# A change to a kernel

A Trainium2 kernel in Tile for eight cores. Each change is traced through the code before it is run; then its result is given, and at the end why.

## The inputs

From the reference program:

~~~python
D_MODEL = 2048
BATCH = 1
SEQ = 256
DEPTH = 2
N_EVEN = (DEPTH + 1) // 2
N_ODD = DEPTH // 2
EPS = 1e-6
D_FF = 4 * D_MODEL
GROUP_DIM = 128
D_A = D_MODEL // 2
D_B = D_MODEL - D_A
N_A_GROUPS = D_A // GROUP_DIM
CHUNK = 128
CONV_WIDTH = 31
D_AB_IN = 2 * D_A + 2 * D_B
N_HEADS = 16
Q_RANK = 512
KV_RANK = 512
NOPE_DIM = 128
ROPE_DIM = 64
V_DIM = 128
QK_DIM = NOPE_DIM + ROPE_DIM
D_MLA_IN = Q_RANK + KV_RANK + ROPE_DIM
ROPE_THETA = 10000.0
Q_BLOCK = 128
ATTN_SCALE = QK_DIM ** -0.5
kernel_name = "hybrid_sgu_conv_mla_adaln_trunk"
_drawn_inputs = setup_float32
def setup_float32(seed: int = 0) -> dict:
    key = jax.random.key(0)
    ks = jax.random.split(key, 32)
    f = jnp.float32
    nrm = lambda k, shp, sc: jax.random.normal(k, shp, f) * sc
    d = D_MODEL
    return {
        "x": nrm(ks[0], (BATCH, SEQ, d), 1.0),
        "c": nrm(ks[1], (BATCH, d), 1.0),
        "norm1_g": 1.0 + nrm(ks[2], (DEPTH, d), 0.02),
        "norm2_g": 1.0 + nrm(ks[3], (DEPTH, d), 0.02),
        "ada_w": nrm(ks[4], (DEPTH, d, 6 * d), 0.5 * d ** -0.5),
        "ada_b": nrm(ks[5], (DEPTH, 6 * d), 0.01),
        "mlp_w1": nrm(ks[6], (DEPTH, d, D_FF), d ** -0.5),
        "mlp_w2": nrm(ks[7], (DEPTH, D_FF, d), D_FF ** -0.5),
        "ab_w_in": nrm(ks[8], (N_EVEN, d, D_AB_IN), d ** -0.5),
        "sgu_norm_g": 1.0 + nrm(ks[9], (N_EVEN, N_A_GROUPS, GROUP_DIM), 0.02),
        "sgu_w": nrm(ks[10], (N_EVEN, N_A_GROUPS, CHUNK, CHUNK), CHUNK ** -0.5),
        "sgu_b": 1.0 + nrm(ks[11], (N_EVEN, N_A_GROUPS, CHUNK), 0.02),
        "conv_w": nrm(ks[12], (N_EVEN, CONV_WIDTH, D_B), CONV_WIDTH ** -0.5),
        "conv_b": nrm(ks[13], (N_EVEN, D_B), 0.01),
        "conv_ln_g": 1.0 + nrm(ks[14], (N_EVEN, D_B), 0.02),
        "conv_ln_b": nrm(ks[15], (N_EVEN, D_B), 0.01),
        "ab_w_out": nrm(ks[16], (N_EVEN, D_A + D_B, d), (D_A + D_B) ** -0.5),
        "mla_w_in": nrm(ks[17], (N_ODD, d, D_MLA_IN), d ** -0.5),
        "mla_q_norm_g": 1.0 + nrm(ks[18], (N_ODD, Q_RANK), 0.02),
        "mla_kv_norm_g": 1.0 + nrm(ks[19], (N_ODD, KV_RANK), 0.02),
        "mla_w_uq": nrm(ks[20], (N_ODD, Q_RANK, N_HEADS * QK_DIM), Q_RANK ** -0.5),
        "mla_w_ukv": nrm(ks[21], (N_ODD, KV_RANK, N_HEADS * (NOPE_DIM + V_DIM)), KV_RANK ** -0.5),
        "mla_q_head_g": 1.0 + nrm(ks[22], (N_ODD, QK_DIM), 0.02),
        "mla_k_head_g": 1.0 + nrm(ks[23], (N_ODD, QK_DIM), 0.02),
        "mla_w_out": nrm(ks[24], (N_ODD, N_HEADS * V_DIM, d), (N_HEADS * V_DIM) ** -0.5),
    }
def setup_float32(seed=0):
    import zlib
    import numpy as np
    out = dict(_drawn_inputs(seed))
    spreads = {}
    factors = {'norm1_g': 8.0,
     'norm2_g': 4.595,
     'sgu_norm_g': 24.179,
     'sgu_b': 8.0,
     'conv_b': 64.0,
     'conv_ln_g': 64.0,
     'conv_ln_b': 64.0,
     'mla_q_norm_g': 30.126,
     'mla_kv_norm_g': 34.966,
     'mla_q_head_g': 31.25,
     'mla_k_head_g': 27.158}
    for name, (base, spread) in spreads.items():
        noise = np.random.default_rng([zlib.crc32(name.encode()), seed]).standard_normal(out[name].shape)
        drawn = base * np.exp(spread * noise) if base else spread * noise
        out[name] = __import__('jax').numpy.asarray(drawn.astype(out[name].dtype))
    for name, factor in factors.items():
        out[name] = (out[name] * factor).astype(out[name].dtype)
    return out
def setup_inputs():
    return {k: jnp.asarray(v).astype(jnp.bfloat16) for k, v in setup_float32(0).items()}
~~~

## The kernel

This version passes the check below. Parts that the changes do not touch are left out, as marked.

~~~python
import numpy as np
import concourse.bass as bass
from concourse import mybir
T = ("core_a", "core_b", "hbm")
G = [list(range(8))]
F32 = mybir.dt.float32
F16 = mybir.dt.float16
BF = mybir.dt.bfloat16
FR = mybir.dt.float32r
AF = mybir.ActivationFunctionType
OP = mybir.AluOpType
AX = mybir.AxisListType
# ... lines 13 to 18 stand in the diff
        "norm1_g": (None, T),
        "norm2_g": (None, T),
        "mlp_w1": (None, None, T),
        "mlp_w2": (None, T, None),
        "sgu_norm_g": (None, T, None),
        "sgu_w": (None, T, None, None),
        "sgu_b": (None, T, None),
        "conv_w": (None, None, T),
        "conv_b": (None, T),
        "conv_ln_g": (None, T),
        "conv_ln_b": (None, T),
        "mla_w_in": (None, T, None),
# ... lines 31 to 43 left out
def _body(tc, ins, outs, es):
    nc = tc.nc
    ins = {k: v[tuple(slice(None) for _ in v.shape)] for k, v in ins.items()}
    out = outs[0]
    dve, act, pool, pe, sp = nc.vector, nc.scalar, nc.gpsimd, nc.tensor, nc.sync
    cpool = es.enter_context(tc.sbuf_pool(name="const", bufs=1))
    wp = es.enter_context(tc.sbuf_pool(name="wts", bufs=1))
    ap_ = es.enter_context(tc.sbuf_pool(name="acts", bufs=2))
    psp = es.enter_context(tc.psum_pool(name="psp", bufs=8))
    def acc(shape):
        return psp.tile(shape, F32, name="acc", tag="ps")
    def sm(shape, dt=F32):
        return psp.tile(shape, dt, name="sm", tag="ps")
    wdmas = []
    depth = [4]
    def wload(dst, src):
        d = sp.dma_start(out=dst, in_=src)
# ... lines 61 to 65 left out
        wdmas.append(d)
    pid = sp.partition_id()
    pida = act.partition_id()
    cin = cpool.tile([128, 16], BF, name="cin")
    act.dma_start(out=cin[:], in_=ins["c"][0].rearrange("(p k) -> p k", k=16))
    xin = cpool.tile([128, 2, 256], BF, name="xin")
    act.dma_start(out=xin[:], in_=ins["x"][0].rearrange("(h t) f -> t h f", t=128))
    rowa = cpool.tile([32, 128], BF, name="rowa")
# ... lines 74 to 79 left out
    rowb = cpool.tile([35, 128], BF, name="rowb")
    rowc = cpool.tile([12, 128], BF, name="rowc")
    vc = cpool.tile([128, 13], F32, name="vc")
    sguw = cpool.tile([128, 128], BF, name="sguw")
    sgub = cpool.tile([128, 128], BF, name="sgub")
# ... lines 85 to 101 left out
    def small_loads_mla():
        pool.dma_start(out=rowc[0:4, :], in_=ins["mla_q_norm_g"][0].rearrange("(m p) -> m p", p=128))
        pool.dma_start(out=rowc[4:8, :], in_=ins["mla_kv_norm_g"][0].rearrange("(m p) -> m p", p=128))
        pool.dma_start(out=rowc[8:9, 0:64], in_=ins["mla_k_head_g"][:, 128:192])
        pool.dma_start(out=rowc[8:9, 64:128], in_=ins["mla_k_head_g"][:, 128:192])
        pool.dma_start(out=rowc[9:10, :], in_=ins["mla_q_head_g"][:, 0:128])
        pool.dma_start(out=rowc[10:11, :], in_=ins["mla_k_head_g"][:, 0:128])
        pool.dma_start(out=rowc[11:12, 0:64], in_=ins["mla_q_head_g"][:, 128:192])
        pool.dma_start(out=rowc[11:12, 64:128], in_=ins["mla_q_head_g"][:, 128:192])
# ... lines 111 to 113 left out
    def load_ada(l, c):
        t = wp.tile([128, 16, 256], BF, name="ada", tag="ada", bufs=4)
        for k in range(0, 16, 4):
            wload(t[:, k:k + 4, :], ada_src[l][:, k:k + 4, bass.ds(pid * 256 + c * 2048, 256)])
        return t
    diag2 = [wp.tile([128, 16, 128], BF, name="diag", tag="w2", bufs=8) for _ in range(2)]
    adat = {}
    for c in (1, 0):
        adat[0, c] = load_ada(0, c)
    abin = {}
    absrc = ins["ab_w_in"][0].rearrange("(k p) (c f) -> p k c f", p=128, c=4)
    for c in (1, 0):
        for k in range(0, 16, 4):
            if k % 8 == 0:
                t = wp.tile([128, 8, 2, 128], BF, name="abin", tag="abin", bufs=4)
# ... lines 129 to 133 left out
    adat[0, 2] = load_ada(0, 2)
    about = []
    for i in range(2):
        t = wp.tile([128, 2048], BF, name="about", tag="about", bufs=2)
# ... lines 138 to 140 left out
        about.append(t)
    for c in (4, 3):
        adat[0, c] = load_ada(0, c)
    def load_w1(l):
        ts = []
        src = ins["mlp_w1"][l].rearrange("(k p) f -> p k f", p=128)
        for k in range(16):
            t = wp.tile([128, 1024], BF, name="w1", tag="w1", bufs=16)
            wload(t[:], src[:, k, :])
            ts.append(t)
        return ts
    def load_w2(l):
        ts = []
        src = ins["mlp_w2"][l].rearrange("(k p) f -> p k f", p=128)
        for k in range(8):
            t = wp.tile([128, 2048], BF, name="w2", tag="w2", bufs=8)
            for q in range(2):
                wload(t[:, q * 1024:(q + 1) * 1024], src[:, k, q * 1024:(q + 1) * 1024])
# ... lines 159 to 164 stand in the diff
    pool.memset(idb[:], 0.0)
    pool.affine_select(out=idb[:], in_=idb[:], compare_op=OP.not_equal, fill=1.0, base=0,
                       pattern=[[-1, 128]], channel_multiplier=1)
    pool.tensor_copy(out=id16[:], in_=idb[:])
    pool.tensor_copy(out=id32[:], in_=idb[:])
    ones32 = cpool.tile([128, 128], F32, name="ones32")
    dve.memset(ones32[:], 1.0)
    onesr = cpool.tile([128, 128], FR, name="onesr")
    dve.tensor_copy(out=onesr[:], in_=ones32[:])
    onesb = cpool.tile([128, 128], BF, name="onesb")
    dve.memset(onesb[:], 1.0)
    lnc = cpool.tile([128, 1], F32, name="lnc")
    dve.memset(lnc[:], 1.0 / 1024)
    o128 = cpool.tile([128, 128], BF, name="o128")
    dve.tensor_scalar(out=o128[:], in0=ones32[:], scalar1=1.0 / 128, scalar2=None, op0=OP.mult)
    o512 = cpool.tile([128, 128], BF, name="o512")
    dve.tensor_scalar(out=o512[:], in0=ones32[:], scalar1=1.0 / 512, scalar2=None, op0=OP.mult)
    ob64 = cpool.tile([128, 128], BF, name="ob64")
# ... lines 183 to 192 left out
    maskb = cpool.tile([128, 128], BF, name="maskb")
# ... lines 194 to 196 left out
    perm = cpool.tile([128, 128], FR, name="perm")
    for q in range(4):
        s = q ^ 1
        pool.tensor_copy(out=perm[:, q * 32:(q + 1) * 32], in_=id32[:, s * 32:(s + 1) * 32])
    act.preload_act_table_set("gelu_apprx_tanh_and_others")
    cth = cpool.tile([128, 16], F32, name="cth")
    act.activation(out=cth[:], in_=cin[:], func=AF.Tanh, scale=0.5)
# ... lines 204 to 206 left out
    cact = cpool.tile([128, 16], F16, name="cact")
    dve.scalar_tensor_tensor(out=cact[:], in0=cth[:], scalar=1.0, in1=ch[:], op0=OP.add, op1=OP.mult)
    vps = sm([128, 32], BF)
    pe.transpose(vps[:], rowa[:], idb[0:32, 0:32])
    va = cpool.tile([128, 32], F32, name="va")
    dve.tensor_copy(out=va[:], in_=vps[:])
    xT = []
    for h in range(2):
        ps = sm([128, 2, 128], BF)
        for j in range(2):
            pe.transpose(ps[:, j, :], xin[:, h, j * 128:(j + 1) * 128], idb[:])
        t = cpool.tile([128, 2, 128], F32, name=f"xT{h}")
        dve.tensor_copy(out=t[:], in_=ps[:])
        xT.append(t)
    def diag(k):
        return diag2[k // 16][:, k % 16, :]
    wst = cpool.tile([128, 128], BF, name="wst")
    vb = cpool.tile([128, 35], F32, name="vb")
    lnh = cpool.tile([128, 2], F32, name="lnh")
    def ab_consts():
        vps2 = sm([128, 35], BF)
        pe.transpose(vps2[:], rowb[:], idb[0:35, 0:35])
        dve.tensor_copy(out=vb[:], in_=vps2[:])
        wps = sm([128, 128], BF)
        pe.transpose(wps[:], sguw[:], idb[:])
        return wps
    def ab_diag(wps):
        for k in range(31):
            if k % 2 == 0:
                act.activation(out=diag(k), in_=idb[:], func=AF.Copy, scale=vb[:, k:k + 1])
            else:
                dve.tensor_scalar(out=diag(k), in0=idb[:], scalar1=vb[:, k:k + 1], scalar2=None, op0=OP.mult)
# ... lines 239 to 242 left out
    ybuf = cpool.tile([128, 30 + 256], F16, name="ybuf")
    dve.memset(ybuf[:, 0:30], 0.0)
    mod = [cpool.tile([128, 12], F32, name=f"mod{l}") for l in range(2)]
    der = [cpool.tile([128, 12], F32, name=f"der{l}") for l in range(2)]
    shc = [cpool.tile([128, 4], F16, name=f"shc{l}") for l in range(2)]
    def ada(l, c):
        wt = adat[l, c]
        ps = sm([128, 2])
        for j in range(2):
            for k in range(16):
                pe.matmul(ps[:, j:j + 1], lhsT=wt[:, k, j * 128:(j + 1) * 128], rhs=cact[:, k:k + 1],
                          start=(k == 0), stop=(k == 15))
        o = 8 + l * 12 + c * 2
        m = mod[l][:, c * 2:c * 2 + 2]
        dve.tensor_tensor(out=m, in0=ps[:], in1=va[:, o:o + 2], op=OP.add)
        if c in (1, 4):
            g = (0 if c == 1 else 4) + l * 2
            d = der[l][:, c * 2:c * 2 + 2]
            dve.scalar_tensor_tensor(out=d, in0=m, scalar=1.0, in1=va[:, g:g + 2], op0=OP.add, op1=OP.mult)
            dve.tensor_scalar(out=d, in0=d, scalar1=XS, scalar2=None, op0=OP.mult)
        elif c in (0, 3):
            q = 0 if c == 0 else 2
            dve.tensor_copy(out=shc[l][:, q:q + 2], in_=m)
        elif c == 5:
            dve.tensor_scalar(out=der[l][:, 10:12], in0=m, scalar1=64.0, scalar2=None, op0=OP.mult)
    def gs(l, n):
        return der[l][:, 2:4] if n == 1 else der[l][:, 8:10]
    def shf(l, n):
        return shc[l][:, 0:2] if n == 1 else shc[l][:, 2:4]
    def allgather(h, dst, src, pat):
        with tc.collective(replica_groups=G, shared_outs=[dst], sems=1, stream=f"s{h}") as cc:
            inc = cc.remote_dma_broadcast_einops(dst.bitcast(mybir.dt.uint16), src.bitcast(mybir.dt.uint16), remote_sem=cc.sems[0], repeat=pat)
            cc.wait_inc(cc.sems[0], inc, acquire=[dst])
    def alltoall(h, dst, src, pat):
        with tc.collective(replica_groups=G, shared_outs=[dst], sems=1, stream=f"s{h}") as cc:
            inc = cc.remote_dma_broadcast_einops(dst.bitcast(mybir.dt.uint16), src.bitcast(mybir.dt.uint16), remote_sem=cc.sems[0], rearrange=pat)
            cc.wait_inc(cc.sems[0], inc, acquire=[dst])
    pay = []
    for h in range(2):
        t = cpool.tile([128, 262], F16, name=f"pay{h}")
        dve.memset(t[:], 0.0)
        pay.append(t)
    def squares(h):
        sq = ap_.tile([128, 2, 128], BF, name="sq", tag="t5", bufs=9)
        act.activation(out=sq[:], in_=xT[h][:], func=AF.Square)
        return sq
    def stats(h):
        sq = squares(h)
        ps = sm([128, 1])
        for j in range(2):
            pe.matmul(ps[:], lhsT=sq[:, j, :], rhs=onesb[:, 0:1], start=(j == 0), stop=(j == 1))
        act.copy(out=pay[h][:, 260:262].bitcast(F32), in_=ps[:])
    def payload_shift(l, n):
        dve.tensor_copy(out=pay[0][:, 0:260].rearrange("p (j c) -> p j c", c=130)[:, :, 128:129],
                        in_=shf(l, n).unsqueeze(2))
    def payload(h, l, n):
        x = xT[h]
# ... lines 300 to 305 left out
    def gather_h(h):
        r = ap_.tile([128, 8, 262], F16, name="hg", tag="hg")
        allgather(h, r[:], pay[h][:], "R p f -> S p R f")
        return r
    def rstd_diag(r):
        st = ap_.tile([128, 4], F32, name="st", tag="st")
        dve.tensor_reduce(out=st[:, 0:1], in_=r[:, :, 260:262].bitcast(F32).rearrange("p r o -> p (r o)"),
                          axis=AX.X, op=OP.add)
        rs = rstd_col(st, 1.0 / 2048)
        dg = ap_.tile([128, 128], FR, name="dg", tag="t5", bufs=9)
        dve.tensor_scalar(out=dg[:], in0=id32[:], scalar1=rs, scalar2=1.0 / XS, op0=OP.mult, op1=OP.mult)
        return dg
    def rstd_bc(dg):
        ps = sm([128, 128])
        pe.matmul(ps[:], lhsT=onesr[:], rhs=dg[:], start=True, stop=True)
        rb = ap_.tile([128, 128], F32, name="rb", tag="rb")
        act.copy(out=rb[:], in_=ps[:])
        return rb
    def rstd_col(st, scale):
        dve.tensor_scalar(out=st[:, 1:2], in0=st[:, 0:1], scalar1=scale, scalar2=EPS, op0=OP.mult, op1=OP.add)
        pool.tensor_tensor(out=st[:, 2:3], in0=st[:, 1:2], in1=mhalf[:, 0:1], op=OP.pow)
        return st[:, 2:3]
    def bc(ap2, n, at=1):
        return ap2.unsqueeze(at).to_broadcast((ap2.shape[0], n, ap2.shape[1]) if at == 1 else (ap2.shape[0], ap2.shape[1], n))
    def kt(r, k):
        return r[:, k // 2, (k % 2) * 130:(k % 2) * 130 + 129]
    def out_proj(h, lhs, rhs, nk, kouter=False):
        y = ap_.tile([128, 16, 128], F16, name="yo", tag="yo")
        banks = {}
        order = [(b, k) for k in range(nk) for b in range(4)] if kouter else [(b, k) for b in range(4) for k in range(nk)]
        for b, k in order:
            if k == 0:
                banks[b] = acc([128, 4, 128])
            for d in range(4):
                dd = b * 4 + d
# ... lines 341 to 347 stand in the diff
            if b % 2 == 0:
                act.copy(out=y[:, b * 4:(b + 1) * 4, :], in_=banks[b][:])
            else:
                dve.tensor_copy(out=y[:, b * 4:(b + 1) * 4, :], in_=banks[b][:])
        r = ap_.tile([128, 8, 2, 128], F16, name="yr", tag="yr", bufs=3)
        alltoall(h, r[:], y[:], "R p (S j) t -> S p R j t")
        yr[h] = r
        yield
    yr = [None, None]
    def resid(h, r, gate):
        ps = sm([128, 2, 128])
        for R in range(8):
            pe.matmul(ps[:], lhsT=id16[:], rhs=r[:, R], start=(R == 0), stop=(R == 7))
        x = xT[h]
        for j in range(2):
            dve.scalar_tensor_tensor(out=x[:, j, :], in0=ps[:, j, :], scalar=gate[:, j:j + 1], in1=x[:, j, :],
                                     op0=OP.mult, op1=OP.add)
    ab = cpool.tile([128, 2, 2, 128], F16, name="ab")
# ... lines 366 to 372 left out
    def ab_mm(r, h, c):
        bk = acc([128, 2, 129])
        n = 129 if h == 0 else 128
        for k in range(16):
            for m in range(2):
                pe.matmul(bk[:, m, 0:n], lhsT=abin[c, k][:, m, :], rhs=kt(r, k)[:, 0:n],
                          start=(k == 0 and m == 0), stop=(k == 15 and m == 1))
        return bk
    def ab_evac(h, c, b, rb):
        if h == 0:
            act.copy(out=biasab[:, 2 * c:2 * c + 2], in_=b[:, :, 128])
            if c == 1:
                dve.tensor_scalar(out=hbias[:], in0=b[:, 1, 128:129], scalar1=0.5, scalar2=None, op0=OP.mult)
        t = ap_.tile([128, 2, 128], F32, name="abt", tag="t1k", bufs=6)
        dve.tensor_tensor(out=t[:], in0=b[:, :, 0:128], in1=bc(rb[:], 2), op=OP.mult)
        return t
    def ab_glu(h, t):
        sg = ap_.tile([128, 128], F32, name="sg", tag="t5", bufs=9)
        act.activation(out=sg[:], in_=t[:, 1, :], func=AF.Tanh, scale=0.5, bias=hbias[:])
        dve.tensor_scalar(out=sg[:], in0=sg[:], scalar1=0.5, scalar2=0.5, op0=OP.mult, op1=OP.add)
        dve.scalar_tensor_tensor(out=ybuf[:, 30 + h * 128:158 + h * 128], in0=t[:, 0, :], scalar=biasab[:, 2:3],
                                 in1=sg[:], op0=OP.add, op1=OP.mult)
    yc = cpool.tile([128, 2, 2, 128], F32, name="yc")
    def ab_conv(h):
        cps = sm([128, 128])
        for k in range(31):
            pe.matmul(cps[:], lhsT=diag(k), rhs=ybuf[:, h * 128 + k:h * 128 + k + 128], start=(k == 0), stop=(k == 30))
        act.activation(out=yc[:, 0, h], in_=cps[:], func=AF.Identity, bias=vb[:, 32:33])
        act.activation(out=yc[:, 1, h], in_=cps[:], func=AF.Square, bias=vb[:, 32:33])
    def ab_stats():
        sps = sm([128, 4])
# ... lines 404 to 406 left out
        sp_ = ap_.tile([128, 8], F16, name="lnp", tag="lnp")
        dve.tensor_tensor(out=sp_[:].bitcast(F32), in0=sps[:], in1=lneps[:], op=OP.add)
        lr = ap_.tile([128, 8, 8], F16, name="lnr", tag="lnr")
        allgather(0, lr[:], sp_[:], "R p f -> S p R f")
        return lr
    def ab_sgu(h, t):
        uv = ap_.tile([128, 2, 128], F16, name="uv", tag="t5", bufs=9)
        act.activation(out=uv[:, 1, :], in_=t[:, 1, :], func=AF.Gelu_apprx_tanh, bias=biasab[:, 1:2])
        yield
        vp = sm([128, 128], F16)
        pe.transpose(vp[:], uv[:, 1, :], id16[:])
        st = ap_.tile([128, 4], F32, name="st", tag="st")
        vsq = ap_.tile([128, 128], F32, name="vsq", tag="t5", bufs=9)
        act.activation(out=vsq[:], in_=vp[:], func=AF.Square, accum_out=st[:, 0:1])
        act.activation(out=uv[:, 0, :], in_=t[:, 0, :], func=AF.Gelu_apprx_tanh, bias=biasab[:, 0:1])
        rv = rstd_col(st, 1.0 / 128)
        yield
        vn = ap_.tile([128, 128], F16, name="vn", tag="t5", bufs=9)
        dve.tensor_scalar(out=vn[:], in0=vp[:], scalar1=rv, scalar2=None, op0=OP.mult)
        mp = sm([128, 128])
        pe.matmul(mp[:], lhsT=vn[:], rhs=wst[:], start=True, stop=True)
        yield
        mx = ap_.tile([128, 128], F32, name="mx", tag="t5", bufs=9)
        dve.scalar_tensor_tensor(out=mx[:], in0=mp[:], scalar=vb[:, 31:32], in1=sgub[:], op0=OP.mult, op1=OP.add)
        dve.tensor_tensor(out=ab[:, 0, h, :], in0=mx[:], in1=uv[:, 0, :], op=OP.mult)
        yield
    def ab_ln1(lr):
        s4 = ap_.tile([128, 4], F32, name="s4", tag="s4")
        dve.tensor_reduce(out=s4[:], in_=lr[:].bitcast(F32).rearrange("p r s -> p s r"), axis=AX.X, op=OP.add)
# ... lines 436 to 442 left out
    def ab_ln2(h, s4, v):
        dg = ap_.tile([128, 2, 128], FR, name="dg2", tag="t1k", bufs=6)
        dve.tensor_scalar(out=dg[:, 0, :], in0=id32[:], scalar1=v[:, 2 + h:3 + h], scalar2=None, op0=OP.mult)
        dve.tensor_scalar(out=dg[:, 1, :], in0=id32[:], scalar1=v[:, 2 + h:3 + h], scalar2=s4[:, h:h + 1],
                          op0=OP.mult, op1=OP.mult)
        ps = sm([128, 2, 128])
        pe.matmul(ps[:], lhsT=onesr[:], rhs=dg[:], start=True, stop=True)
        return ps
    def ab_ln3(h, ps):
        z = ap_.tile([128, 128], F32, name="z", tag="t5", bufs=9)
        dve.scalar_tensor_tensor(out=z[:], in0=yc[:, 0, h, :], scalar=lnh[:, 0:1], in1=ps[:, 0, :],
                                 op0=OP.mult, op1=OP.mult)
        z2 = ap_.tile([128, 128], F32, name="z2", tag="t5", bufs=9)
        dve.scalar_tensor_tensor(out=z2[:], in0=ps[:, 1, :], scalar=lnh[:, 0:1], in1=z[:],
                                 op0=OP.mult, op1=OP.subtract)
        th = ap_.tile([128, 128], F32, name="th", tag="t5", bufs=9)
        lt = act.activation(out=th[:], in_=z2[:], func=AF.Tanh, scale=-1.0, bias=lnh[:, 1:2])
        z3 = ap_.tile([128, 128], F32, name="z3", tag="t5", bufs=9)
        dve.tensor_scalar(out=z3[:], in0=z2[:], scalar1=-1.0, scalar2=lnh[:, 1:2], op0=OP.mult, op1=OP.add)
        return lt, th, z3
    def ab_ln4(h, th, z3):
# ... lines 464 to 507 stand in the diff
    W9 = 9 * 16
    PW = W9 + 32 + 10
    kT = cpool.tile([128, 2, 256], F16, name="kT")
    krz = cpool.tile([128, 2, 256], F16, name="krz")
    pool.memset(krz[:], 0.0)
    vt = cpool.tile([128, 2, 2, 128], F16, name="vt")
    mbias = cpool.tile([128, 10], F32, name="mbias")
    ln1 = []
    pls, crs = [None, None], [None, None]
    wqr = cpool.tile([128, 4, 128], BF, name="wqr")
    def mla_front(h):
        sq = squares(h)
        p = payload(h, 1, 1)
        yield
        n = 129 if h == 0 else 128
        banks = [acc([128, 3, n]) for _ in range(3)]
        pl = ap_.tile([128, 8, PW], F16, name="pl", tag="pl", bufs=1)
        for b in range(3):
            for q in range(3):
                m = b * 3 + q
                for j in range(2):
                    pe.matmul(banks[b][:, q, :], lhsT=win[j][:, m * 128:(m + 1) * 128],
                              rhs=p[:, j * 130:j * 130 + n], start=(j == 0), stop=(j == 1))
            o = pl[:, :, b * 48:(b + 1) * 48].rearrange("p s (m t) -> p s m t", t=16)
            i = banks[b][:, :, 0:128].rearrange("p m (s t) -> p s m t", t=16)
            (act.copy if b != 1 else dve.tensor_copy)(out=o, in_=i)
        sps = sm([128, 128])
        for j in range(2):
            pe.matmul(sps[:], lhsT=onesb[:], rhs=sq[:, j, :], start=(j == 0), stop=(j == 1))
        dve.tensor_copy(out=pl[:, :, W9:W9 + 32].bitcast(F32), in_=sps[:].rearrange("p (s t) -> p s t", t=16))
        if h == 0:
            for b in range(3):
                dve.tensor_copy(out=pl[:, :, W9 + 32 + b * 3:W9 + 35 + b * 3], in_=bc(banks[b][:, :, 128], 8))
            pool.memset(pl[:, :, PW - 1:PW], 0.0)
        else:
            pool.memset(pl[:, :, W9 + 32:PW], 0.0)
        r = ap_.tile([128, 8, PW], F16, name="plr", tag="yr", bufs=3)
        alltoall(h, r[:], pl[:], "R p S w -> S p R w")
        pls[h] = r
        yield
    def mla_mid(h):
        r = pls[h]
        ps = sm([128, PW])
        for R in range(8):
            pe.matmul(ps[:, 0:W9], lhsT=id16[:], rhs=r[:, R, 0:W9], start=(R == 0), stop=(R == 7))
        if h == 0:
            for R in range(8):
                pe.matmul(ps[:, W9 + 32:PW], lhsT=id16[:], rhs=r[:, R, W9 + 32:PW], start=(R == 0), stop=(R == 7))
        ms = ap_.tile([128, 16], F32, name="ms", tag="ms")
        dve.tensor_reduce(out=ms[:], in_=r[:, :, W9:W9 + 32].bitcast(F32).rearrange("p r t -> p t r"),
                          axis=AX.X, op=OP.add)
        ln1.append(act.activation(out=ms[:], in_=ms[:], func=AF.Ln, scale=1.0 / 2048, bias=epst))
        act.activation(out=ms[:], in_=ms[:], func=AF.Exp, scale=-0.5, bias=ln16[:])
        if h == 0:
            act.copy(out=mbias[:], in_=ps[:, W9 + 32:PW])
        yield
        c = ap_.tile([128, 9, 16], F32, name="c9", tag="c9")
        dve.tensor_tensor(out=c[:], in0=ps[:, 0:W9].rearrange("p (m t) -> p m t", t=16), in1=bc(ms[:], 9), op=OP.mult)
        dve.tensor_tensor(out=c[:], in0=c[:], in1=bc(mbias[:, 0:9], 16, at=2), op=OP.add)
        c2 = ap_.tile([128, 9, 16], BF, name="c92", tag="c92")
        act.activation(out=c2[:], in_=c[:], func=AF.Square)
        cg = ap_.tile([128, 9, 16], F32, name="cg", tag="cg")
        dve.tensor_tensor(out=cg[:], in0=c[:], in1=bc(vc[:, 0:9], 16, at=2), op=OP.mult)
        p2 = sm([128, 3, 16])
# ... lines 572 to 577 left out
        yield
        r2 = ap_.tile([128, 3, 16], F32, name="r2", tag="r2")
        act.activation(out=r2[:], in_=p2[:], func=AF.Ln, bias=epst)
        act.activation(out=r2[:], in_=r2[:], func=AF.Exp, scale=-0.5)
        cn = ap_.tile([128, 9, 16], F16, name="cn", tag="cn")
        kr = ap_.tile([128, 16], FR, name="kr", tag="kr")
        dve.tensor_tensor(out=kr[:], in0=cg[:, 8, :], in1=r2[:, 2, :], op=OP.mult)
        p3 = sm([128, 16])
        pe.matmul(p3[:], lhsT=perm[:], rhs=kr[:], start=True, stop=True)
        for g in range(2):
            dve.tensor_tensor(out=cn[:, 4 * g:4 * g + 4, :], in0=cg[:, 4 * g:4 * g + 4, :], in1=bc(r2[:, g, :], 4),
# ... lines 589 to 593 left out
        dve.tensor_tensor(out=cn[:, 8, :], in0=kr1[:], in1=kr2[:], op=OP.add)
        cr = ap_.tile([128, 8, 9, 16], F16, name="cr", tag="cr")
        allgather(h, cr[:].rearrange("p r m t -> p r (m t)"), cn[:].rearrange("p m t -> p (m t)"), "R p w -> S p R w")
        crs[h] = cr
        yield
    def mla_back(h):
        cr = crs[h]
        hs = slice(h * 128, (h + 1) * 128)
        nk = (h + 1) * 128
        nb = h + 1
        pk, pq, pv = acc([128, 2, 128]), acc([128, 3, 128]), acc([128, 2, 128])
        wq3 = [wuq[:, m, :].rearrange("p (e f) -> p e f", f=192) for m in range(4)]
# ... lines 606 to 609 left out
        sk = ap_.tile([128, 2, 128], BF, name="sk", tag="t1k", bufs=6)
        act.activation(out=sk[:], in_=pk[:], func=AF.Square)
        for m in range(4):
            pe.matmul(pq[:, 2, :], lhsT=wqr[:, m, :], rhs=cr[:, :, m, :], start=(m == 0), stop=(m == 3))
# ... lines 614 to 616 left out
        sq = ap_.tile([128, 3, 128], BF, name="sq3", tag="t15", bufs=2)
        act.activation(out=sq[:], in_=pq[:], func=AF.Square)
        q0 = ap_.tile([128, 128], FR, name="q0", tag="t5", bufs=9)
        dve.tensor_scalar(out=q0[:], in0=pq[:, 2, :], scalar1=vc[:, 11:12], scalar2=None, op0=OP.mult)
# ... lines 621 to 623 left out
        cT = ap_.tile([128, 4, 128], F16, name="cT", tag="cT")
        dve.tensor_copy(out=cT[:].rearrange("p m (r t) -> p m r t", t=16), in_=cr[:, :, 4:8, :].rearrange("p r m t -> p m r t"))
        nk_ = acc([128, 2, 128])
        pe.matmul(nk_[:], lhsT=o128[:], rhs=sk[:], start=True, stop=True)
        rk = ap_.tile([128, 2, 128], F32, name="rk", tag="t1k", bufs=6)
        act.activation(out=rk[:], in_=nk_[:], func=AF.Ln, bias=epst)
        act.activation(out=rk[:], in_=rk[:], func=AF.Exp, scale=-0.5)
        nq_ = acc([128, 3, 128])
        pe.matmul(nq_[:, 0:2, :], lhsT=o128[:], rhs=sq[:, 0:2, :], start=True, stop=True)
        pe.matmul(nq_[:, 2, :], lhsT=ob64[:], rhs=sq[:, 2, :], start=True, stop=True)
        pr_ = sm([128, 128])
        pe.matmul(pr_[:], lhsT=perm[:], rhs=q0[:], start=True, stop=True)
        for m in range(4):
            pe.matmul(pv[:], lhsT=cT[:, m, :], rhs=wk3[m][:, :, 128:256], start=(m == 0), stop=(m == 3))
        yield
        rq = ap_.tile([128, 3, 128], F32, name="rq", tag="t15", bufs=2)
        act.activation(out=rq[:], in_=nq_[:], func=AF.Ln, bias=epst)
        act.activation(out=rq[:], in_=rq[:], func=AF.Exp, scale=-0.5)
        q1 = ap_.tile([128, 128], F32, name="q1", tag="t5", bufs=9)
        dve.tensor_tensor(out=q1[:], in0=q0[:].bitcast(F32), in1=cos_t[:, hs], op=OP.mult)
        q2 = ap_.tile([128, 128], F32, name="q2", tag="t5", bufs=9)
        dve.tensor_tensor(out=q2[:], in0=pr_[:], in1=sin_t[:, hs], op=OP.mult)
        dve.tensor_tensor(out=q1[:], in0=q1[:], in1=q2[:], op=OP.add)
        dve.tensor_tensor(out=kT[:, :, hs], in0=pk[:], in1=rk[:], op=OP.mult)
        act.copy(out=vt[:, h, :, :], in_=pv[:])
        qT = ap_.tile([128, 3, 128], F16, name="qT", tag="t1k", bufs=6)
        dve.scalar_tensor_tensor(out=qT[:, 0:2, :], in0=pq[:, 0:2, :], scalar=vc[:, 12:13], in1=rq[:, 0:2, :],
                                 op0=OP.mult, op1=OP.mult)
        dve.tensor_tensor(out=qT[:, 2, :], in0=q1[:], in1=rq[:, 2, :], op=OP.mult)
        yield
        mxx = ap_.tile([128, 2], F32, name="mxx", tag="mxx")
        sums = ap_.tile([128, 2], F32, name="sme", tag="sme")
        pr = ap_.tile([128, 2, 256], F16, name="pr", tag="t1k", bufs=6)
        pT = ap_.tile([128, 2, 2, 128], F16, name="pT", tag="t1k", bufs=6)
        oT = ap_.tile([128, 2, 128], F16, name="oT", tag="t5", bufs=9)
        for e in range(2):
            sc = acc([128, nk])
            pe.matmul(sc[:], lhsT=qT[:, e, :], rhs=kT[:, e, 0:nk], start=True, stop=False)
            pe.matmul(sc[:], lhsT=qT[:, 2, :], rhs=krz[:, e, 0:nk], start=False, stop=False)
            pe.matmul(sc[:, h * 128:nk], lhsT=idb[:], rhs=maskb[:], start=False, stop=True)
            dve.tensor_reduce(out=mxx[:, e:e + 1], in_=sc[:], axis=AX.X, op=OP.max)
            dve.tensor_scalar(out=mxx[:, e:e + 1], in0=mxx[:, e:e + 1], scalar1=-SCALE, scalar2=None, op0=OP.mult)
            act.activation(out=pr[:, e, 0:nk], in_=sc[:], func=AF.Exp, scale=SCALE, bias=mxx[:, e:e + 1],
                           accum_out=sums[:, e:e + 1])
        yield
        tps = []
        for e in range(2):
            dve.reciprocal(out=sums[:, e:e + 1], in_=sums[:, e:e + 1])
            dr = ap_.tile([128, 128], F16, name="dr", tag="t5", bufs=9)
            dve.tensor_scalar(out=dr[:], in0=id16[:], scalar1=sums[:, e:e + 1], scalar2=None, op0=OP.mult)
            tp = sm([128, nb, 128])
# ... lines 675 to 680 stand in the diff
                pe.matmul(op_[:], lhsT=vt[:, b, e, :], rhs=pT[:, e, b, :], start=(b == 0), stop=(b == nb - 1))
            (act.copy if e == 0 else dve.tensor_copy)(out=oT[:, e, :], in_=op_[:])
# ... lines 683 to 697 stand in the diff
        stats(h)
        payload(h, l, n)
        rr[h] = gather_h(h)
    def step(g, n=1):
        for _ in range(n):
            next(g)
    def drain(g):
        for _ in g:
            pass
    E = mybir.EngineType
    es.enter_context(tc.manual_schedule(engines={E.PE, E.Activation, E.DVE}))
    for h in H:
        stats(h)
    wps = ab_consts()
    ada(0, 1)
    for h in H:
        payload(h, 0, 1)
    ada(0, 0)
    payload_shift(0, 1)
    for h in H:
        rr[h] = gather_h(h)
    ab_diag(wps)
    depth[0] = 4
    w2t = {0: load_w2(0)}
    adat[0, 5] = load_ada(0, 5)
    dg = rstd_diag(rr[0])
    bk0 = ab_mm(rr[0], 0, 1)
    rb0 = rstd_bc(dg)
    dg = rstd_diag(rr[1])
    ab_glu(0, ab_evac(0, 1, bk0, rb0))
    bk1 = ab_mm(rr[1], 1, 1)
    rb1 = rstd_bc(dg)
# ... lines 730 to 732 left out
    bk0 = ab_mm(rr[0], 0, 0)
# ... lines 734 to 736 left out
    step(g0)
    bk1 = ab_mm(rr[1], 1, 0)
    step(g0)
    g1 = ab_sgu(1, ab_evac(1, 0, bk1, rb1))
    s4, v4 = ab_ln1(lr)
    step(g1)
    step(g0)
    step(g1)
    ada(0, 2)
    lp0 = ab_ln2(0, s4, v4)
    step(g0)
    step(g1)
    lp1 = ab_ln2(1, s4, v4)
    lt0, th0, z0 = ab_ln3(0, lp0)
    step(g1)
    o0 = out_proj(0, lambda k: about[k], lambda k: ab[:, k, 0, :], 2, kouter=True)
    step(o0)
    ab_ln4(0, th0, z0)
    lt1, th1, z1 = ab_ln3(1, lp1)
    step(o0)
    ab_ln4(1, th1, z1)
    drain(o0)
    drain(out_proj(1, lambda k: about[k], lambda k: ab[:, k, 1, :], 2))
    for c in (4, 3):
        ada(0, c)
    payload_shift(0, 2)
    for h in H:
        resid(h, yr[h], mod[0][:, 4:6])
        next_h(h, 0, 2)
    small_loads_mla()
    for c in (1, 0):
        adat[1, c] = load_ada(1, c)
    win = []
    wsrc = ins["mla_w_in"][0].rearrange("(j p) f -> p j f", p=128)
    for j in range(2):
        t = wp.tile([128, 1152], BF, name="win", tag="abin", bufs=4)
        wload(t[:, 0:1088], wsrc[:, j])
        wload(t[:, 1088:1152], wsrc[:, j, 1024:1088])
        win.append(t)
    depth[0] = 3
    wukv = wp.tile([128, 4, 512], BF, name="wukv", tag="abin", bufs=4)
    wload(wukv[:], ins["mla_w_ukv"][0].rearrange("(m p) f -> p m f", p=128))
    wuq = wp.tile([128, 4, 384], BF, name="wuq", tag="abin", bufs=4)
    wload(wuq[:], ins["mla_w_uq"][0].rearrange("(m p) f -> p m f", p=128))
    wmo = []
    for i in range(2):
        t = wp.tile([128, 2048], BF, name="wmo", tag="about", bufs=2)
        for q in range(2):
            wload(t[:, q * 1024:(q + 1) * 1024], ins["mla_w_out"][0][i * 128:(i + 1) * 128, q * 1024:(q + 1) * 1024])
# ... lines 786 to 852 stand in the diff
~~~

## The check

Each version is built for the chip and then run in the instruction-level simulator with its race detector on. The run must end, and the outputs must be finite and agree with the reference within bounds. A version can fail by a data race, a semaphore race, a deadlock, NaN or inf, wrong values, a read of memory that it has not written, or a refusal by the build. The simulator fills memory that was never written with NaN and refuses most reads of bytes that still belong to an earlier tile. Tile gives a tile its slot at its first write; tiles of one tag take their slots in the order in which the code first writes them, while other ready work may be reordered; a deadlock over slots is found when the kernel is built.

## Change 1, to the kernel above

~~~diff
--- before.py
+++ after.py
@@ -13,6 +13,12 @@
 EPS = 1e-6
 XS = 1.0 / 16.0
 SCALE = 192 ** -0.5
+ORDER = """
+tab p p a05 vec a11 a10 sh1 r0 f0 f0 p p p i0 p p i0 p p late i0 wr
+r1 f1 f1 b0 b0 i1 b0 i1 a12 b0 b0 i1 b0 b0 b0 b0 b0 a14 a13 sh2 b1 n0 b1 b1
+m0 m0 b1 d0 m0 m0 b1 m0 m0 b1 b1 b1 b1 b1 m0 m0 n1 d1 m0 m0 m0 m0 m0 x0 x1
+m1 m1 m1 m1 m1 m1 m1 m1 m1 a15 gb q0 q0 q0 q0 q0 q0 q0 q0 q0 q1 q1 z0 q1 q1 z0 q1 q1 q1 q1 q1 z1 z1
+"""
 def input_shard_spec():
     return {
         "x": (None, None, T),
@@ -159,6 +165,12 @@
             ts.append(t)
         return ts
     w1t = {0: load_w1(0)}
+    wz = cpool.tile([128, 512], BF, name="wz")
+    dve.memset(wz[:], 0.0)
+    def warm(n):
+        ps = acc([128, 512])
+        for _ in range(n):
+            pe.matmul(ps[:], lhsT=idb[:], rhs=wz[:], start=True, stop=True)
     id16 = cpool.tile([128, 128], F16, name="id16")
     idb = cpool.tile([128, 128], BF, name="idb")
     id32 = cpool.tile([128, 128], F32, name="id32")
@@ -341,7 +353,7 @@
                 pe.matmul(banks[b][:, d, :], lhsT=lhs(k)[:, dd * 128:(dd + 1) * 128], rhs=rhs(k),
                           start=(k == 0 and d == 0), stop=(k == nk - 1 and d == 3))
             if k < nk - 1:
-                if kouter and b == 3:
+                if (kouter and b == 3) or (not kouter and nk == 8 and k == 3):
                     yield
                 continue
             yield
@@ -464,44 +476,111 @@
         dve.scalar_tensor_tensor(out=ab[:, 1, h, :], in0=th[:], scalar=1.0, in1=z3[:], op0=OP.add, op1=OP.mult)
     bias1 = [cpool.tile([128, 8], F32, name=f"bias1_{l}") for l in range(2)]
     aa = [None, None]
-    def mlp1(h, l, r, dg, kouter=False):
+    GR = {0: [(0, 3), (3, 6), (6, 8)], 1: [(0, 4), (4, 8)]}
+    def mlp1_mm(h, l, r, ps, m0, m1, k):
         n = 129 if h == 0 else 128
-        groups = [(0, 3), (3, 6), (6, 8)] if h == 0 else [(0, 4), (4, 8)]
-        ng = len(groups)
+        for m in range(m0, m1):
+            pe.matmul(ps[:, m - m0, :], lhsT=w1t[l][k][:, m * 128:(m + 1) * 128], rhs=kt(r, k)[:, 0:n],
+                      start=(k == 0 and m == m0), stop=(k == 15 and m == m1 - 1))
+    def mlp1_evac(h, l, a, rb, ps, m0, m1):
+        if h == 0:
+            dve.tensor_scalar(out=bias1[l][:, m0:m1], in0=ps[:, :, 128], scalar1=0.125, scalar2=None, op0=OP.mult)
+        t = ap_.tile([128, m1 - m0, 128], F32, name="mt", tag="t2k", bufs=2)
+        dve.tensor_tensor(out=t[:], in0=ps[:, :, 0:128], in1=bc(rb[:], m1 - m0), op=OP.mult)
+        u = ap_.tile([128, m1 - m0, 128], F16, name="mu_", tag="t1k", bufs=6)
+        for m in range(m0, m1):
+            act.activation(out=u[:, m - m0, :], in_=t[:, m - m0, :], func=AF.Relu, scale=0.125,
+                           bias=bias1[l][:, m:m + 1])
+        dve.tensor_tensor(out=a[:, m0:m1, :], in0=u[:], in1=u[:], op=OP.mult)
+    def mlp1(h, l, dg):
         a = ap_.tile([128, 8, 128], F16, name="a", tag="a")
         aa[h] = a
-        banks = [acc([128, m1 - m0, n]) for m0, m1 in groups]
-        order = [(k, g) for k in range(16) for g in range(ng)] if kouter else \
-                [(k, g) for g in range(ng) for k in range(16)]
+        n = 129 if h == 0 else 128
         rb = None
-        def evac(gi):
-            (m0, m1), ps = groups[gi], banks[gi]
-            if h == 0:
-                dve.tensor_scalar(out=bias1[l][:, m0:m1], in0=ps[:, :, 128], scalar1=0.125, scalar2=None, op0=OP.mult)
-            t = ap_.tile([128, m1 - m0, 128], F32, name="mt", tag="t2k", bufs=2)
-            dve.tensor_tensor(out=t[:], in0=ps[:, :, 0:128], in1=bc(rb[:], m1 - m0), op=OP.mult)
-            u = ap_.tile([128, m1 - m0, 128], F16, name="mu_", tag="t1k", bufs=6)
-            for m in range(m0, m1):
-                act.activation(out=u[:, m - m0, :], in_=t[:, m - m0, :], func=AF.Relu, scale=0.125,
-                               bias=bias1[l][:, m:m + 1])
-            dve.tensor_tensor(out=a[:, m0:m1, :], in0=u[:], in1=u[:], op=OP.mult)
-        for i, (k, g) in enumerate(order):
-            m0, m1 = groups[g]
-            for m in range(m0, m1):
-                pe.matmul(banks[g][:, m - m0, :], lhsT=w1t[l][k][:, m * 128:(m + 1) * 128], rhs=kt(r, k)[:, 0:n],
-                          start=(k == 0 and m == m0), stop=(k == 15 and m == m1 - 1))
-            if i == (len(order) * 3 // 8 if kouter else 12):
-                rb = rstd_bc(dg)
-            if not kouter and k == 15:
-                evac(g)
+        for g, (m0, m1) in enumerate(GR[h]):
+            ps = acc([128, m1 - m0, n])
+            for k in range(16):
+                mlp1_mm(h, l, rr[h], ps, m0, m1, k)
+                if g == 0 and k == 12:
+                    rb = rstd_bc(dg[h])
+                if k % 4 == 3 and k < 15:
+                    yield
+            yield
+            mlp1_evac(h, l, a, rb, ps, m0, m1)
+        yield
+    def mlp1_both(l, dg, lead=4):
+        banks = []
+        for h in range(2):
+            aa[h] = ap_.tile([128, 8, 128], F16, name="a", tag="a")
+            banks.append([acc([128, m1 - m0, 129 - h]) for m0, m1 in GR[h]])
+        rb = [None, None]
+        for i in range(16 + lead):
+            if i < 16:
+                for g, (m0, m1) in enumerate(GR[0]):
+                    mlp1_mm(0, l, rr[0], banks[0][g], m0, m1, i)
+                if i == 8:
+                    rb[0] = rstd_bc(dg[0])
+            if i == 16:
+                for g, (m0, m1) in enumerate(GR[0]):
+                    mlp1_evac(0, l, aa[0], rb[0], banks[0][g], m0, m1)
+            if i >= lead:
+                for g, (m0, m1) in enumerate(GR[1]):
+                    mlp1_mm(1, l, rr[1], banks[1][g], m0, m1, i - lead)
+                if i == 12:
+                    rb[1] = rstd_bc(dg[1])
+        for g, (m0, m1) in enumerate(GR[1]):
+            mlp1_evac(1, l, aa[1], rb[1], banks[1][g], m0, m1)
+    xtok, gateb = [], []
+    def final_prep(h):
+        ps = sm([128, 256])
+        for j in range(2):
+            pe.transpose(ps[:, j * 128:(j + 1) * 128], xT[h][:, j, :], id32[:])
+        t = ap_.tile([128, 256], F32, name="xtok", tag="t1k", bufs=6)
+        act.copy(out=t[:], in_=ps[:])
+        return t
+    def gate_prep():
+        dg = ap_.tile([128, 2, 128], FR, name="dg2", tag="t1k", bufs=6)
+        for j in range(2):
+            dve.tensor_scalar(out=dg[:, j, :], in0=id32[:], scalar1=der[1][:, 10 + j:11 + j], scalar2=None, op0=OP.mult)
+        ps = sm([128, 256])
+        pe.matmul(ps[:], lhsT=onesr[:], rhs=dg[:].rearrange("p j t -> p (j t)"), start=True, stop=True)
+        t = ap_.tile([128, 256], F32, name="gateb", tag="t1k", bufs=6)
+        act.copy(out=t[:], in_=ps[:])
+        gateb.append(t)
+    fin = [[None, None], [None, None]]
+    def mlp2_tok(h):
+        a = aa[h]
+        y = ap_.tile([128, 2, 8, 128], F16, name="yo", tag="yo")
+        wv = [w2t[1][k][:].rearrange("p (s j c) -> p s j c", s=8, j=2) for k in range(8)]
+        for j in range(2):
+            for q in range(2):
+                ps = acc([128, 4, 128])
+                for k in range(8):
+                    pe.matmul(ps[:], lhsT=a[:, k, :], rhs=wv[k][:, 4 * q:4 * q + 4, j, :], start=(k == 0), stop=(k == 7))
+                    if k == 3:
+                        yield
                 yield
-            elif kouter and g == ng - 1 and k % 4 == 3:
-                if k == 15:
-                    for gi in range(ng):
-                        evac(gi)
+                (act.copy if q == 0 else dve.tensor_copy)(out=y[:, j, 4 * q:4 * q + 4, :], in_=ps[:])
+            r = ap_.tile([128, 8, 128], F16, name="yrj", tag="yr", bufs=3)
+            alltoall(h, r[:], y[:, j].rearrange("p s c -> p (s c)"), "R p (S c) -> S p R c")
+            fin[h][j] = r
+        yield
+    def final(h):
+        og = ap_.tile([128, 8, 2, 128], BF, name="og", tag="hg")
+        for j in range(2):
+            r = fin[h][j]
+            ps = sm([128, 128])
+            for R in range(8):
+                pe.matmul(ps[:], lhsT=id16[:], rhs=r[:, R, :], start=(R == 0), stop=(R == 7))
+            t = ap_.tile([128, 128], F32, name="ft", tag="t5", bufs=9)
+            dve.tensor_tensor(out=t[:], in0=ps[:], in1=gateb[0][:, j * 128:(j + 1) * 128], op=OP.mult)
+            o = ap_.tile([128, 128], BF, name="ot", tag="ot")
+            dve.tensor_tensor(out=o[:], in0=t[:], in1=xtok[h][:, j * 128:(j + 1) * 128], op=OP.add)
+            allgather(h, og[:, :, j, :], o[:], "R p f -> S p R f")
+            if j == 0:
                 yield
-            elif k % 8 == 7 and not kouter:
-                yield
+        sp.dma_start(out=out[0, h * 128:(h + 1) * 128, :], in_=og[:].rearrange("p r j f -> p (r j f)"))
+        yield
     def mlp2(h, l, kouter=False):
         a = aa[h]
         return out_proj(h, lambda k: w2t[l][k], lambda k: a[:, k, :], 8, kouter)
@@ -675,6 +754,7 @@
             for b in range(nb):
                 pe.matmul(tp[:, b, :], lhsT=pr[:, e, b * 128:(b + 1) * 128], rhs=dr[:], start=True, stop=True)
             (act.copy if e == 0 else dve.tensor_copy)(out=pT[:, e, 0:nb, :], in_=tp[:])
+        yield
         for e in range(2):
             op_ = sm([128, 128])
             for b in range(nb):
@@ -683,15 +763,6 @@
         yield
         for _ in out_proj(h, lambda k: wmo[k], lambda k: oT[:, k, :], 2, kouter=True):
             yield
-    def tail(h):
-        ps = sm([128, 256])
-        for j in range(2):
-            pe.transpose(ps[:, j * 128:(j + 1) * 128], xT[h][:, j, :], id32[:])
-        o = ap_.tile([128, 256], BF, name="ot", tag="ot")
-        act.copy(out=o[:], in_=ps[:])
-        og = ap_.tile([128, 8, 256], BF, name="og", tag="hg")
-        allgather(h, og[:], o[:], "R p f -> S p R f")
-        sp.dma_start(out=out[0, h * 128:(h + 1) * 128, :], in_=og[:].rearrange("p r f -> p (r f)"))
     H = range(2)
     rr = [None, None]
     def next_h(h, l, n):
@@ -786,67 +857,45 @@
         wmo.append(t)
     adat[1, 2] = load_ada(1, 2)
     dgs = [rstd_diag(rr[h]) for h in H]
-    drain(mlp1(0, 0, rr[0], dgs[0], kouter=True))
-    drain(mlp1(1, 0, rr[1], dgs[1]))
+    mlp1_both(0, dgs)
     drain(mlp2(0, 0, kouter=True))
-    p1 = mlp2(1, 0)
-    step(p1)
-    ada(0, 5)
-    vps3 = sm([128, 12], BF)
-    pe.transpose(vps3[:], rowc[:], idb[0:12, 0:12])
-    dve.tensor_copy(out=vc[:, 0:12], in_=vps3[:])
-    dve.tensor_tensor(out=vc[:, 12:13], in0=vc[:, 9:10], in1=vc[:, 10:11], op=OP.mult)
-    pre = act.preload_act_table_set("natural_log_exp_and_others")
-    for c in (1, 0):
-        ada(1, c)
     depth[0] = 3
     for c in (4, 3):
         adat[1, c] = load_ada(1, c)
     w1t[1] = load_w1(1)
-    payload_shift(1, 1)
-    b0, f1, i0, i1, b1 = mla_back(0), mla_front(1), mla_mid(0), mla_mid(1), mla_back(1)
-    resid(0, yr[0], der[0][:, 10:12])
-    drain(mla_front(0))
-    step(p1, 2)
-    step(i0)
-    step(p1)
-    step(i0)
-    drain(p1)
-    w2t[1] = load_w2(1)
-    adat[1, 5] = load_ada(1, 5)
-    drain(i0)
-    dve.tensor_copy(out=wqr[:].rearrange("p m (e f) -> p m e f", f=64),
-                    in_=wuq[:].rearrange("p m (e f) -> p m e f", f=192)[:, :, :, 128:192])
-    resid(1, yr[1], der[0][:, 10:12])
-    drain(f1)
-    step(b0, 2)
-    step(i1)
-    step(b0)
-    step(i1)
-    ada(1, 2)
-    step(b0)
-    drain(i1)
-    drain(b0)
-    for c in (4, 3):
-        ada(1, c)
-    payload_shift(1, 2)
-    step(b1)
-    resid(0, yr[0], mod[1][:, 4:6])
-    next_h(0, 1, 2)
-    drain(b1)
-    m0 = mlp1(0, 1, rr[0], rstd_diag(rr[0]))
-    step(m0, 4)
-    resid(1, yr[1], mod[1][:, 4:6])
-    next_h(1, 1, 2)
-    dg1 = rstd_diag(rr[1])
-    drain(m0)
-    drain(mlp1(1, 1, rr[1], dg1))
-    ada(1, 5)
-    drain(mlp2(0, 1))
-    p1 = mlp2(1, 1)
-    step(p1, 2)
-    resid(0, yr[0], der[1][:, 10:12])
-    tail(0)
-    drain(p1)
-    resid(1, yr[1], der[1][:, 10:12])
-    tail(1)
+    def vecs():
+        vps3 = sm([128, 12], BF)
+        pe.transpose(vps3[:], rowc[:], idb[0:12, 0:12])
+        dve.tensor_copy(out=vc[:, 0:12], in_=vps3[:])
+        dve.tensor_tensor(out=vc[:, 12:13], in0=vc[:, 9:10], in1=vc[:, 10:11], op=OP.mult)
+    def wrope():
+        dve.tensor_copy(out=wqr[:].rearrange("p m (e f) -> p m e f", f=64),
+                        in_=wuq[:].rearrange("p m (e f) -> p m e f", f=192)[:, :, :, 128:192])
+    def late_loads():
+        w2t[1] = load_w2(1)
+        adat[1, 5] = load_ada(1, 5)
+    def after_mla(h):
+        resid(h, yr[h], mod[1][:, 4:6])
+        next_h(h, 1, 2)
+    pre = []
+    def table():
+        pre.append(act.preload_act_table_set("natural_log_exp_and_others"))
+    def dg_of(h):
+        dgs[h] = rstd_diag(rr[h])
+    gens = {"p": mlp2(1, 0), "i0": mla_mid(0), "i1": mla_mid(1), "f0": mla_front(0), "f1": mla_front(1),
+            "b0": mla_back(0), "b1": mla_back(1), "m0": mlp1(0, 1, dgs), "m1": mlp1(1, 1, dgs),
+            "q0": mlp2_tok(0), "q1": mlp2_tok(1), "z0": final(0), "z1": final(1)}
+    acts_ = {"vec": vecs, "wr": wrope, "tab": table, "late": late_loads, "w": lambda: warm(2),
+             "a05": lambda: ada(0, 5), "a11": lambda: ada(1, 1), "a10": lambda: ada(1, 0), "a12": lambda: ada(1, 2),
+             "a14": lambda: ada(1, 4), "a13": lambda: ada(1, 3), "a15": lambda: ada(1, 5),
+             "sh1": lambda: payload_shift(1, 1), "sh2": lambda: payload_shift(1, 2),
+             "r0": lambda: resid(0, yr[0], der[0][:, 10:12]), "r1": lambda: resid(1, yr[1], der[0][:, 10:12]),
+             "n0": lambda: after_mla(0), "n1": lambda: after_mla(1), "d0": lambda: dg_of(0), "d1": lambda: dg_of(1),
+             "x0": lambda: xtok.append(final_prep(0)), "x1": lambda: xtok.append(final_prep(1)), "gb": gate_prep}
+    for tok in ORDER.split():
+        if tok in gens:
+            next(gens[tok])
+        else:
+            acts_[tok]()
+    for g in gens.values():
+        assert next(g, None) is None, "a stage is not finished"
~~~

### Trace

1. The hunks in order.
   - `ORDER` is a schedule string.
   - `wz` takes 1024 bytes per partition; `warm` is a helper.
   - `out_proj` gains a yield at k == 3 when nk is 8 and `kouter` is false.
   - `mlp1` is split into `mlp1_mm`, `mlp1_evac`, `mlp1` and `mlp1_both` (tags ps, a, t2k, t1k).
   - New `final_prep` and `gate_prep` hold t1k tiles; `mlp2_tok` uses yo and yr; `final` uses hg, t5 and the new tag ot.
   - `mla_back` gains one yield between the `pT` loop and the `op_` loop.
   - `tail` goes away.
   - The hand-written step sequence becomes a token loop over `gens` and `acts_`, followed by an assert per generator.

2. `warm`: the token "w" is absent from `ORDER`, so `warm` is never called. `wz` is written by its memset and never read. The name `idb` is bound later but used only inside the function. This closes.

3. `mlp1_both`: do its banks fit? `aa` gets two a tiles, and the accumulators number 3 + 2 = 5. Each `rstd_bc` adds one bank that its copy releases, for a peak of 6 or 7 out of 8. At i = 0 only h = 0 runs k = 0. At i = 8 both run, with h = 1 at k = 4. At i = 16 h = 0 is evacuated while h = 1 runs k = 12, and i = 19 gives k = 15. `rb[0]` is set at 8 and read at 16; `rb[1]` is set at 12 and read after the loop. Each bank opens with start at k == 0 on its first m only, so the bank-wide clear that the Trainium skill's PSUM page describes happens once per bank. This closes.

4. Token counts against yields, for p, i, f, m, q and z.
   - p is `mlp2(1, 0)` with nk = 8 and `kouter` false: two yields for each of 4 banks, plus one at the end, is 9. `ORDER` has 2 + 3 + 2 + 2 = 9.
   - `mla_front` has 2 yields, and f0 and f1 have 2 tokens each.
   - `mla_mid` prints 3 yields, and i0 and i1 have 3 each.
   - m0 is 3 groups × 4 + 1 = 13; tokens 2 + 2 + 2 + 2 + 5 = 13.
   - m1 is 2 × 4 + 1 = 9; tokens 9.
   - `mlp2_tok` is 4 × 2 + 1 = 9; q0 has 9, and q1 has 2 + 2 + 5 = 9.
   - `final` has 2, matching z0 and z1.
   - The fourth m0 step reads `dg[0]` at k == 12, and d0 stands after the second m0 token, so the diagonal is fresh.

   All of these agree, including the last yield of each.

5. Token count for `mla_back`. Printed yields: after the `pv` matmuls (1), after `qT` (2), after the score loop (3), the added one after `pT` (4), and after `oT` (5). Then `out_proj(..., 2, kouter=True)` follows. With nk = 2 the order is k = 0 for b = 0..3, then k = 1 for b = 0..3. The line `if (kouter and b == 3)` yields once at k = 0; each b at k = 1 yields before its evacuation; and after `yr[h] = r` comes one more. That is 1 + 4 + 1 = 6, and 5 + 6 = 11. Lines 606 to 609, 614 to 616 and 621 to 623 are left out; a yield there could only raise the count.

6. Tokens for b0: "b0 b0", "b0", "b0 b0", "b0 b0 b0 b0 b0" make 10. Tokens for b1: "b1", "b1 b1", "b1", "b1", "b1 b1 b1 b1 b1" make 10 as well. So each generator is one short. After the tenth step it rests at the bare `yield` for b = 3 at k = 1. Bank 3's matmuls are issued, but `dve.tensor_copy(out=y[:, 12:16, :], ...)`, the `alltoall` and `yr[h] = r` are not.

7. Does the closing assert catch this? `next(g, None) is None` is true for an exhausted generator and also for one that yields None. For b0 it runs the missing evacuation and exchange, receives None, and passes. The leftover code is therefore emitted at the very end of the program, after q1 and z1. `gens` order puts b0, then b1, there.

8. What do n0 and n1 read? `after_mla(0)` calls `resid(0, yr[0], ...)`. `yr[0]` is still the tile from `mlp2(0, 0)`, already added at r0. That is a wrong value by itself: the MLP sum is added again with another gate, and the attention output never enters. The yr tag has 3 slots: old `yr[0]`, plr of h = 0, then p's result. plr of h = 1 can take the first plr's slot, since `mla_mid(0)` has read that tile in its first step. So the stale reads do not block on yr.

9. What stays held by the unfinished generators? `y` in `out_proj` has tag yo in `ap_`, whose default is bufs=2. b0's `y` is first written at its eighth step, by `act.copy` of bank 0, and its last accessors, the dve copy of bank 3 and the exchange, sit at the end of the program. b1's `y` is the same. p's `y` is complete by then. So from b1's eighth step on, both yo slots belong to b0 and b1.

10. Then q0: `y = ap_.tile([128, 2, 8, 128], F16, name="yo", tag="yo")`. Its first write is `act.copy(out=y[:, 0, 0:4, :])` at the third q0 step. It needs a slot, and neither yo tile can be released until b0's or b1's last dve copy and exchange. Could the dve copy go ahead early, since its bank is full? The code enters `tc.manual_schedule(engines={E.PE, E.Activation, E.DVE})`, which names DVE, so DVE keeps the written order. q0's copy with q == 1, `dve.tensor_copy(out=y[:, 0, 4:8, :])`, stands ahead of b0's remaining dve copy and needs that same slot. q0 waits for b0's release, and b0's last write waits behind q0: a cycle.

11. Does a block arise earlier? PSUM: b0 keeps one bank open from its out projection. b1's first step holds pk, pq, pv, nq_ and pr_ (nk_ is released), so 6 with the open one, and n0's single tiles fit. During b1's projection it is 1 + 4 plus one for m0, or 6. Later 2 banks stay open and 6 remain for m, x, gb and q. No earlier block appears. t1k keeps two xtok tiles and `gateb`, which leaves 3 slots for u and dg2. That is enough.

12. Forecast. Both findings come from the same missing step. The stale `yr` reads would give wrong values, but those show only in a run. The yo cycle is met while slots are assigned, on every schedule that keeps the written DVE order, so the build should stop with a deadlock. What remains uncertain is the builder's freedom on DVE.

Verdict before the run: it deadlocks (chance of passing: 3 in 100).

### Result

The version deadlocked.

~~~text
concourse.bass_interp.DeadlockException: Deadlock detected!
Tile yo_2901 (needed by I-2911, InstTensorCopy from kernel.py::563) is waiting for a slot of tag 'yo' (without tag= or offset=, a tile's tag is its name) of pool 'acts' (bufs=2); all of that tag's slots are held by yo_2226, yo_2556.
If the tiles on a line above must be live at the same time, raise bufs= for their tag or give some of them another tag.
Core 0, ins I-2925, InstRemoteDMABroadcastHostgenTriggerAnt from kernel.py::290 deadlocked waiting for instruction I-2921, InstTensorCopy from kernel.py::563 to complete in instruction I-2925
Core 0, ins I-2925, InstRemoteDMABroadcastHostgenTriggerAnt from kernel.py::290 deadlocked waiting for instruction I-2911, InstTensorCopy from kernel.py::563 to complete in instruction I-2925
Core 0, ins I-2926, InstRemoteWaitInc from kernel.py::291 deadlocked waiting for instruction I-2925, InstRemoteDMABroadcastHostgenTriggerAnt from kernel.py::290 to complete in instruction I-2926
Core 0, ins I-2936, InstTensorCopy from kernel.py::563 deadlocked waiting for instruction I-2911, InstTensorCopy from kernel.py::563 to start in instruction I-2936
Core 0, ins I-2946, InstTensorCopy from kernel.py::563 deadlocked waiting for instruction I-2921, InstTensorCopy from kernel.py::563 to start in instruction I-2946
Core 0, ins I-2948, InstRemoteDMABroadcastHostgenTriggerAnt from kernel.py::289 deadlocked waiting for instruction I-2926, InstRemoteWaitInc from kernel.py::291 to start in instruction I-2948
Core 0, ins I-2949, InstRegisterAlu from kernel.py::289 deadlocked waiting for instruction I-2925, InstRemoteDMABroadcastHostgenTriggerAnt from kernel.py::290 to start in instruction I-2949
Core 0, ins I-2950, InstRemoteDMABroadcastHostgenTriggerAnt from kernel.py::290 deadlocked waiting for instruction I-2948, InstRemoteDMABroadcastHostgenTriggerAnt from kernel.py::289 to complete in instruction I-2950
[cut]
~~~

## Trying a fix

Steps 5, 6 and 10 found this fault. `yo_2226` and `yo_2556` are the `y` tiles of b0 and b1; `yo_2901` is q0's, first written by I-2911. The printed message is cut. Each eleven-yield generator needs one more token, placed before n0 and n1 respectively.

~~~diff
--- before.py
+++ after.py
@@ -16,6 +16,6 @@
 ORDER = """
 tab p p a05 vec a11 a10 sh1 r0 f0 f0 p p p i0 p p i0 p p late i0 wr
-r1 f1 f1 b0 b0 i1 b0 i1 a12 b0 b0 i1 b0 b0 b0 b0 b0 a14 a13 sh2 b1 n0 b1 b1
-m0 m0 b1 d0 m0 m0 b1 m0 m0 b1 b1 b1 b1 b1 m0 m0 n1 d1 m0 m0 m0 m0 m0 x0 x1
+r1 f1 f1 b0 b0 i1 b0 i1 a12 b0 b0 i1 b0 b0 b0 b0 b0 b0 a14 a13 sh2 b1 n0 b1 b1
+m0 m0 b1 d0 m0 m0 b1 m0 m0 b1 b1 b1 b1 b1 b1 m0 m0 n1 d1 m0 m0 m0 m0 m0 x0 x1
 m1 m1 m1 m1 m1 m1 m1 m1 m1 a15 gb q0 q0 q0 q0 q0 q0 q0 q0 q0 q1 q1 z0 q1 q1 z0 q1 q1 q1 q1 q1 z1 z1
 """
~~~

The eleventh steps finish bank 3's copy, the exchange and `yr[h] = r` before n0 and n1 read `yr`, so both `yo` tiles can be released before q0. The `yr` tag's three slots suffice, because z0 has read q0's results before q1 sends its second. No new tile is added. A fault first reached in `final` or `mlp2_tok`, or in a left-out line, remains possible but unlikely. Chance of passing: 88 in 100.

The patched version passed the check.

The passing run confirms both added tokens together; neither was tested alone, and the patched version was not run on a chip. The patch cures the fault for the check and gives up nothing of the change. The try's eleven yields assume that the lines left out of `mla_back` hold none, and the pass agrees. The closing `assert next(g, None) is None` is another place to mend: it still accepts a generator that yields None.

## Why change 1 failed

The deciding rule comes from the code and the message: a `yo` slot is released only after its tile's last access, and `manual_schedule` keeps the written order on DVE. The last DVE copies of `b0` and `b1` are written after q0's DVE copy into the waiting tile, so they can never run to free a slot. Before the change, `drain(b0)` and `drain(b1)` ran each generator to its end, whatever its number of yields.

On a chip. The build stops while the instructions are being ordered, so no program exists and nothing reaches a chip.

The trace in hindsight. The forecast was right, and by the real cause. Steps 5 to 7 decided it, and steps 9 and 10 carried it to the cycle. One false phrase stands in step 1: "the new tag ot". The removed `tail` already used `tag="ot"`.

Step 5 rested partly on left-out lines for a further yield. The pass with 11 tokens shows that there is none: a twelfth yield would again leave the last stage unrun until the closing loop. The bank and t1k sums of step 11 were made for the failing version. The patched version bears out that t1k suffices; it does not test the bank sums as written, because it leaves no bank of `b0` or `b1` open.

The second fault of step 8, stale `yr` at `n0` and `n1`, was not run. The patched version lacks it, since the eleventh step sets `yr[h]` before each of those tokens.

To carry over. When a schedule string drives generators one `next` per token, count the yields of each generator, nested ones included, against its tokens. A closing `next(g, None) is None` also accepts a generator that yields None, so it runs a missing last stage late instead of reporting it.
